# A change to a kernel

A Trainium2 kernel in Tile for eight cores. Each change is traced through the code before it is run; then its result is given, and at the end why.

## The inputs

From the reference program:

~~~python
D_MODEL = 1024
BATCH = 1
SEQ = 256
DEPTH = 2
N_MIXERS = 2
N_A_LAYERS = (DEPTH + 1) // 2
N_B_LAYERS = DEPTH // 2
EPS = 1e-6
D_FF = ((8 * D_MODEL // 3 + 127) // 128) * 128
A_DK = 128
A_DV = 128
A_HEADS = D_MODEL // A_DK
A_CONV = 4
A_CHUNK = 64
B_HD = 64
B_HEADS = D_MODEL // B_HD
B_KV_HEADS = 4
B_WINDOW = 128
B_BLOCK = 128
kernel_name = "hybrid_gdn_swa_sink_macaron"
_drawn_inputs = setup_float32
def setup_float32(seed: int = 0) -> dict:
    key = jax.random.key(0)
    ks = iter(jax.random.split(key, 32))
    f32 = jnp.float32
    nrm = lambda shape, scale: jax.random.normal(next(ks), shape, f32) * scale
    gain = lambda shape: 1.0 + 0.02 * jax.random.normal(next(ks), shape, f32)
    D = D_MODEL
    a_in_cols = 2 * A_HEADS * A_DK + 2 * A_HEADS * A_DV + 2 * A_HEADS
    b_in_cols = (B_HEADS + 2 * B_KV_HEADS) * B_HD
    dt = jnp.exp(jax.random.uniform(next(ks), (N_A_LAYERS, A_HEADS), f32, np.log(1e-3), np.log(1e-1)))
    return {
        "x": jax.random.normal(next(ks), (BATCH, SEQ, D), f32),
        "ffn1_norm": gain((DEPTH, D)),
        "ffn1_w_gu": nrm((DEPTH, D, 2 * D_FF), D ** -0.5),
        "ffn1_w_down": nrm((DEPTH, D_FF, D), D_FF ** -0.5),
        "mix_norm": gain((DEPTH, D)),
        "ffn2_norm": gain((DEPTH, D)),
        "ffn2_w_gu": nrm((DEPTH, D, 2 * D_FF), D ** -0.5),
        "ffn2_w_down": nrm((DEPTH, D_FF, D), D_FF ** -0.5),
        "a_w_in": nrm((N_A_LAYERS, D, a_in_cols), D ** -0.5),
        "a_w_conv": nrm((N_A_LAYERS, A_CONV, 2 * A_HEADS * A_DK + A_HEADS * A_DV), A_CONV ** -0.5),
        "a_A_log": jnp.log(jax.random.uniform(next(ks), (N_A_LAYERS, A_HEADS), f32, 1.0, 16.0)),
        "a_dt_bias": dt + jnp.log(-jnp.expm1(-dt)),
        "a_out_norm": gain((N_A_LAYERS, A_DV)),
        "a_w_out": nrm((N_A_LAYERS, A_HEADS * A_DV, D), (A_HEADS * A_DV) ** -0.5),
        "b_w_in": nrm((N_B_LAYERS, D, b_in_cols), D ** -0.5),
        "b_b_in": nrm((N_B_LAYERS, b_in_cols), 0.02),
        "b_sinks": nrm((N_B_LAYERS, B_HEADS), 1.0),
        "b_w_out": nrm((N_B_LAYERS, B_HEADS * B_HD, D), (B_HEADS * B_HD) ** -0.5),
        "b_b_out": nrm((N_B_LAYERS, D), 0.02),
        "final_norm": gain((D,)),
    }
def setup_float32(seed=0):
    import zlib
    import numpy as np
    out = dict(_drawn_inputs(seed))
    spreads = {}
    factors = {'ffn1_norm': 4.236,
     'mix_norm': 2.841,
     'ffn2_norm': 5.599,
     'a_out_norm': 5.77,
     'b_b_in': 18.434,
     'b_sinks': 28.48,
     'b_b_out': 28.976,
     'final_norm': 8.025}
    for name, (base, spread) in spreads.items():
        noise = np.random.default_rng([zlib.crc32(name.encode()), seed]).standard_normal(out[name].shape)
        drawn = base * np.exp(spread * noise) if base else spread * noise
        out[name] = __import__('jax').numpy.asarray(drawn.astype(out[name].dtype))
    for name, factor in factors.items():
        out[name] = (out[name] * factor).astype(out[name].dtype)
    return out
def setup_inputs():
    return {k: jnp.asarray(v).astype(jnp.bfloat16) for k, v in setup_float32(0).items()}
~~~

## The kernel

This version passes the check below. Parts that the changes do not touch are left out, as marked.

~~~python
import numpy as np
import concourse.bass as bass
import concourse.tile as tile
from concourse import mybir
BF = mybir.dt.bfloat16
F32 = mybir.dt.float32
AF = mybir.ActivationFunctionType
OP = mybir.AluOpType
AX = mybir.AxisListType
G8 = [list(range(8))]
EIGHT = ("core_a", "core_b", "hbm")
NEG = -1.0e30
# ... lines 13 to 25 left out
def _consts():
    i = np.arange(128)
    row, col = i[:, None], i[None, :]
    eye = (row == col).astype(np.float32)
    upper = (row <= col).astype(np.float32)
    def blk(n):
        return (row // n == col // n)
    f = [eye, upper, upper]
    f32 = np.concatenate(f, axis=1).astype(np.float32)
    b = [
        eye,
        0.5 * eye,
        ((row < col) & blk(16)).astype(np.float32),
# ... lines 39 to 48 stand in the diff
    return f32, b16
def kernel(tc, ins, outs):
    nc = tc.nc
    out = outs[0]
    cf_np, cb_np = _consts()
    cf_d = nc.inline_tensor(cf_np, name="constf")
    import ml_dtypes
    cb_d = nc.inline_tensor(cb_np.astype(ml_dtypes.bfloat16), name="constb")
    V, A, T, P, S = nc.vector, nc.scalar, nc.tensor, nc.gpsimd, nc.sync
    with tc.sbuf_pool(name="const", bufs=1) as cp, \
            tc.sbuf_pool(name="work", bufs=2) as wp, \
            tc.psum_pool(name="ps", bufs=2) as pp:
        def ps(tag, shape=(128, 512), dt=F32, bufs=2):
            return pp.tile(list(shape), dt, tag=tag, name=tag, bufs=bufs)
        cnt = [0]
        def sb(shape, dt, name, bufs=2):
            return wp.tile(shape, dt, tag=name, name=name, bufs=bufs)
        pid = nc.sync.partition_id()
        kvo = (pid // 2) * 64
        xin = cp.tile([128, 2, 1024], BF, name="xin")
        cb = cp.tile([128, cb_np.shape[1]], BF, name="cb")
        cf = cp.tile([128, cf_np.shape[1]], F32, name="cf")
        stack = cp.tile([28, 128], BF, name="stack")
        xown = cp.tile([128, 2, 128], BF, name="xown")
        wgu = {(l, f): cp.tile([128, 8, 2, 352], BF, name=f"wgu{l}{f}") for l in range(2) for f in (1, 2)}
        wd = {(l, f): cp.tile([128, 3, 1024], BF, name=f"wd{l}{f}") for l in range(2) for f in (1, 2)}
        wa = cp.tile([128, 8, 514], BF, name="wa")
        wao = cp.tile([128, 1024], BF, name="wao")
        wb = cp.tile([128, 8, 320], BF, name="wb")
        wbo = cp.tile([128, 1024], BF, name="wbo")
        alog = cp.tile([128, 1], BF, name="alog")
        adt = cp.tile([128, 1], BF, name="adt")
        aon = cp.tile([128, 128], BF, name="aon")
        bv = cp.tile([128, 64], BF, name="bv")
        snk = cp.tile([128, 2], BF, name="snk")
        fnw = cp.tile([128, 1024], BF, name="fnw")
        bsrc = ins["b_b_in"][0:1, :]
        gate = [None]
        def ld(out_, in_, eng=None):
            i = (eng or S).dma_start(out=out_, in_=in_)
# ... lines 89 to 100 stand in the diff
        asrc = ins["a_w_in"][0].rearrange("(c p) n -> p c n", p=128)
        def load_wa(s):
            ld(wa[:, :, s * 128:s * 128 + 128], asrc[:, :, bass.ds(pid * 128 + s * 1024, 128)])
        def load_ab():
            with nc.allow_non_contiguous_dma(reason="two gate columns"):
                for s in range(2):
                    ld(wa[:, :, 512 + s:513 + s], asrc[:, :, bass.ds(pid + 4096 + 8 * s, 1)])
        bws = ins["b_w_in"][0].rearrange("(c p) n -> p c n", p=128)
        A.dma_start(out=cb[:, 0:128], in_=cb_d[:, 0:128])
        A.dma_start(out=stack[0:8, :], in_=ins["ffn1_norm"][0:1, :].rearrange("l (c f) -> (l c) f", f=128))
        A.dma_start(out=xin[:, 0, :], in_=ins["x"][0, 0:128, :])
        A.dma_start(out=xin[:, 1, :], in_=ins["x"][0, 128:256, :])
        load_gu(0, 1, 0, 8)
        load_wd(0, 1)
# ... lines 115 to 153 stand in the diff
        def cfs(i):
# ... lines 155 to 161 stand in the diff
        ones8 = cp.tile([8, 128], F32, name="ones8")
        V.memset(ones8[:], 1.0)
        mhalf = cp.tile([128, 4], F32, name="mhalf")
        V.memset(mhalf[:], -0.5)
# ... lines 166 to 169 left out
        tabs = []
        def after(inst, prev):
            tc.add_manual_dep(inst.ins, prev.ins.name, mybir.DependencyInfo(mybir.DependencyClass.NoSync, mybir.DependencyReason.DATA), reason="one table set at a time")
        def act(**kw):
            i = A.activation(**kw)
            tabs.append(i)
            return i
        def preload(func):
# ... lines 178 to 181 left out
            tabs.append(i)
        wt = cp.tile([128, 28], F32, name="wt")
# ... lines 184 to 186 left out
        st_dst = [[cp.tile([8, 128], F32, name=f"rt{s}{h}") for h in range(2)] for s in range(NSUB - 1)]
        x32 = [cp.tile([128, 128], F32, name=f"x32_{h}") for h in range(2)]
        x32w = [cp.tile([128, 128], F32, name=f"x32w_{h}") for h in range(2)]
        for grp in (a2a_dst, ag_dst):
# ... lines 191 to 197 stand in the diff
            def sent():
                gate[0] = cc.last_trigger.ins.name
                for f_ in load_plan(nex[0]):
                    f_()
                nex[0] += 1
            def a2a(src, s, h):
                sem = sems.pop(0)
                n = cc.remote_dma_broadcast_einops(a2a_dst[s][h][:], src[:], remote_sem=sem, rearrange="R p S t -> S p R t")
                cc.wait_inc(sem, n, acquire=[a2a_dst[s][h][:]])
                sent()
            def ag(src, s, h):
                sem = sems.pop(0)
                n = cc.remote_dma_broadcast_einops(ag_dst[s][h][:], src[:], remote_sem=sem, repeat="R p t -> S p R t")
# ... lines 211 to 213 left out
            def ag_stat(src, s, h):
                sem = sems.pop(0)
                n = cc.remote_dma_broadcast_einops(st_dst[s][h][:], src[:], remote_sem=sem, repeat="R p t -> S (R p) t")
                cc.wait_inc(sem, n, acquire=[st_dst[s][h][:]])
                sent()
# ... lines 219 to 223 left out
            for h in range(2):
                ss = sb([128, 1], F32, "ss0")
                junk = sb([128, 1024], BF, "src")
                A.activation(out=junk[:], in_=xin[:, h, :], func=AF.Square, accum_out=ss[:])
                m = sb([128, 1], F32, "rsm")
                V.tensor_scalar(out=m[:], in0=ss[:], scalar1=1.0 / 1024, scalar2=1e-6, op0=OP.mult, op1=OP.add)
                rs[h] = sb([128, 1], F32, "rsr")
                P.tensor_tensor(out=rs[h][:], in0=m[:], in1=mhalf[:, 0:1], op=OP.pow)
                t = sb([128, 8, 128], BF, "xT0")
                for q in range(2):
                    pt = ps("d", (128, 1024), BF)
                    for c in range(4):
                        T.transpose(pt[:, c * 128:(c + 1) * 128], xin[:, h, (4 * q + c) * 128:(4 * q + c + 1) * 128], eye)
                    V.tensor_tensor(out=t[:, 4 * q:4 * q + 4, :], in0=pt[:, 0:512].rearrange("p (c t) -> p c t", c=4),
# ... lines 238 to 244 stand in the diff
                if part == 0:
                    pt = ps("t", (128, 1024), BF)
                    for h in range(2):
                        T.transpose(pt[:, h * 128:(h + 1) * 128], xown[:, h, :], eye)
                    for h in range(2):
                        V.tensor_copy(out=x32[h][:], in_=pt[:, h * 128:(h + 1) * 128])
                        V.tensor_scalar(out=x32w[h][:], in0=x32[h][:], scalar1=wt[:, 8:9], scalar2=None, op0=OP.mult)
            def stat_col(s, h):
                pc = ps("c", bufs=1)
                T.matmul(pc[:, 0:1], lhsT=st_dst[s][h][:], rhs=ones8[:, 0:1], start=True, stop=True)
                m = sb([128, 1], F32, "rsm")
                V.tensor_scalar(out=m[:], in0=pc[:, 0:1], scalar1=1.0 / 1024, scalar2=1e-6, op0=OP.mult, op1=OP.add)
                rs[h] = sb([128, 1], F32, "rsr")
                P.tensor_tensor(out=rs[h][:], in0=m[:], in1=mhalf[:, 0:1], op=OP.pow)
            def rr_row(h):
                pc = ps("c", bufs=1)
                T.matmul(pc[:, 0:128], lhsT=rs[h][:].to_broadcast([128, 128]), rhs=eyef, start=True, stop=True)
# ... lines 262 to 271 stand in the diff
                stat = None
                if s > 0:
                    xT[h] = ag_dst[s - 1][h]
                pg = pg_next.pop() if s == 0 and h == 1 else ps("gu", bufs=3)
                pa, pb = ps("gu", bufs=3), ps("t" if s == 0 and h == 0 else "gu", bufs=2 if s == 0 and h == 0 else 3)
                parts = ((pa, 0, 256), (pb, 256, 352))
                sg = sb([128, 352], F32, "sg")
                hh = sb([128, 352], BF, "hh")
                hT = sb([128, 3, 128], BF, "hT")
                ph = ps("t", (128, 1024), BF)
                def g_mm(c):
                    T.matmul(pg[:, 0:352], lhsT=xT[h][:, c, :], rhs=w[:, c, 0, :], start=c == 0, stop=c == 7)
                def u_mm(c, i):
                    p_, c0, c1 = parts[i]
                    T.matmul(p_[:, 0:c1 - c0], lhsT=xT[h][:, c, :], rhs=w[:, c, 1, c0:c1], start=c == 0, stop=c == 7)
                def silu():
                    act(out=sg[:], in_=pg[:, 0:352], func=AF.Silu, scale=rs[h][:])
# ... lines 289 to 294 stand in the diff
                            g_mm(c)
                    silu()
                    if h == 0:
                        pg1 = ps("gu", bufs=3)
# ... lines 299 to 383 stand in the diff
                V.tensor_scalar(out=neA[:, 0:1], in0=neA[:, 1:2], scalar1=-1.0, scalar2=None, op0=OP.mult)
# ... lines 385 to 391 stand in the diff
                    for c in range(8):
                        T.matmul(dst, lhsT=wa[:, c, i * 128:(i + 1) * 128], rhs=x_[:, c, :], start=c == 0, stop=c == 7)
                    pq[i] = dst
                proj(1, ps("gu", bufs=3)[:, 0:128])
                stat_col(0, h)
                hrs = sb([128, 1], F32, "hrs")
                V.tensor_scalar(out=hrs[:], in0=rs[h][:], scalar1=0.5, scalar2=None, op0=OP.mult)
                pab = ps("t")
# ... lines 400 to 402 left out
                pq02 = ps("gu", bufs=3)
# ... lines 404 to 408 left out
                qkv = sb([128, 3, 128], BF, "qkv")
# ... lines 410 to 447 left out
                rqk = sb([128, 2], F32, "rqk")
                qkn = sb([128, 4, 128], BF, "qkn")
                qkT = sb([128, 4, 128], BF, "qkT")
                def l2(i):
                    c_ = slice(i, i + 1)
                    V.scalar_tensor_tensor(out=jk[:, i, :], in0=qkv[:, i, :], scalar=1.0, in1=qkv[:, i, :], op0=OP.mult, op1=OP.mult, accum_out=ssq[:, c_])
                    V.tensor_scalar(out=ssq[:, c_], in0=ssq[:, c_], scalar1=1e-6, scalar2=None, op0=OP.add)
                    P.tensor_tensor(out=rqk[:, c_], in0=ssq[:, c_], in1=mhalf[:, 0:1], op=OP.pow)
                    V.tensor_scalar(out=qkn[:, i, :], in0=qkv[:, i, :], scalar1=rqk[:, c_], scalar2=None, op0=OP.mult)
# ... lines 457 to 467 left out
                DD = sb([128, 2, 128], F32, "DD")
# ... lines 469 to 475 left out
                else:
                    eG = sb([128, 1], F32, "eG")
                    act(out=eG[:], in_=Gc[:], func=AF.Exp)
                    eGs = sb([128, 1], F32, "eGs")
                    V.tensor_scalar(out=eGs[:], in0=eG[:], scalar1=128.0 ** -0.5, scalar2=None, op0=OP.mult)
                pt2 = ps("t", (128, 1024), BF)
                T.transpose(pt2[:, 128:256], qkn[:, 1, :], eye)
                T.transpose(pt2[:, 256:384], qkn[:, 2, :], eye)
                V.tensor_copy(out=qkT[:, 1:3, :].rearrange("p a b -> p (a b)"), in_=pt2[:, 128:384])
                yield
                qT, kT, kbT = qkT[:, 0, :], qkT[:, 1, :], qkT[:, 2, :]
                pk = ps("t")
                T.matmul(pk[:, 0:128], lhsT=kbT, rhs=kT, start=True, stop=True)
                T.matmul(pk[:, 128:256], lhsT=kT, rhs=kbT, start=True, stop=True)
                NN = sb([128, 2, 128], BF, "NN")
# ... lines 491 to 561 stand in the diff
                    V.tensor_scalar(out=kdec[:], in0=qkn[:, 1, :], scalar1=kd[:], scalar2=None, op0=OP.mult)
                    r_ap = qkv[:, 2, :]
                else:
                    pks = ps("t")
                    T.matmul(pks[:, 0:128], lhsT=kT, rhs=Sst[:], start=True, stop=True)
# ... lines 567 to 569 left out
                    V.scalar_tensor_tensor(out=r_[:], in0=pks[:, 0:128], scalar=neG[:], in1=qkv[:, 2, :], op0=OP.mult, op1=OP.add)
# ... lines 571 to 577 left out
                po = ps("gu", bufs=3)
                if h == 1:
                    T.matmul(po[:, 0:128], lhsT=qkT[:, 3, :], rhs=Sst[:], start=True, stop=False)
                T.matmul(po[:, 0:128], lhsT=AqT[:], rhs=vn[:], start=h == 0, stop=True)
                if h == 0:
                    pS = ps("t")
                    T.matmul(pS[:, 0:128], lhsT=kdec[:], rhs=vn[:], start=True, stop=True)
                    A.activation(out=Sst[:], in_=pS[:, 0:128], func=AF.Copy)
                sso = sb([128, 1], F32, "sso")
                A.activation(out=jk[:, 0, :], in_=po[:, 0:128], func=AF.Square, accum_out=sso[:])
                ro = sb([128, 1], F32, "ro")
# ... lines 589 to 596 stand in the diff
                pt3 = ps("t", (128, 1024), BF)
                T.transpose(pt3[:, 0:128], og[:], eye)
                ogT = sb([128, 128], BF, "ogT")
                V.tensor_copy(out=ogT[:], in_=pt3[:, 0:128])
# ... lines 601 to 617 stand in the diff
            def swa(h):
                x_ = xT[h] = ag_dst[3][h]
                pq = ps("gu", bufs=3)
                for i in range(2):
                    for c in range(8):
                        T.matmul(pq[:, i * 128:(i + 1) * 128], lhsT=wb[:, c, i * 128:(i + 1) * 128], rhs=x_[:, c, :], start=c == 0, stop=c == 7)
# ... lines 624 to 626 left out
                pv = ps("gu", bufs=3)
# ... lines 628 to 643 left out
                psc = [ps("gu", bufs=3), ps("d")]
                for hd in range(2):
                    b0 = 64 * hd
                    for bi, (blk, msk) in enumerate(blocks):
                        o_ = psc[hd][:, bi * 128:bi * 128 + 128]
# ... lines 649 to 665 left out
                pn = sb([128, 2, 256], BF, "pn")
# ... lines 667 to 670 left out
                for hd in range(2):
                    for bi in range(len(blocks)):
                        o_ = hd * nk + bi * 128
# ... lines 674 to 678 left out
                for hd in range(2):
                    for bi, (blk, _m) in enumerate(blocks):
                        o_ = hd * nk + bi * 128
                        T.matmul(po[64 * hd:64 * hd + 64, 0:128], lhsT=vts[blk][:], rhs=pT[:, o_:o_ + 128],
                                 start=bi == 0, stop=bi == len(blocks) - 1)
                oT = sb([128, 128], BF, "oT")
                V.tensor_copy(out=oT[:], in_=po[:, 0:128])
                yield
                out_proj(wbo, oT, 4, h)
            def final(h):
# ... lines 689 to 694 stand in the diff
                ag(xs, 5, h)
            def final2(h):
                g = ag_dst[5][h][:].rearrange("p a b -> p (a b)")
                sf = sb([128, 2], F32, "sf")
                junk = sb([128, 1024], BF, "src")
                A.activation(out=junk[:, 0:512], in_=g[:, 0:512], func=AF.Square, accum_out=sf[:, 0:1])
                V.scalar_tensor_tensor(out=junk[:, 512:1024], in0=g[:, 512:1024], scalar=1.0, in1=g[:, 512:1024],
                                       op0=OP.mult, op1=OP.mult, accum_out=sf[:, 1:2])
                st = sb([128, 1], F32, "st2")
                V.tensor_tensor(out=st[:], in0=sf[:, 0:1], in1=sf[:, 1:2], op=OP.add)
                m = sb([128, 1], F32, "rsm")
                V.tensor_scalar(out=m[:], in0=st[:], scalar1=1.0 / 1024, scalar2=1e-6, op0=OP.mult, op1=OP.add)
                rf = sb([128, 1], F32, "rf")
                P.tensor_tensor(out=rf[:], in0=m[:], in1=mhalf[:, 0:1], op=OP.pow)
                ot = sb([128, 1024], BF, "ot")
                V.scalar_tensor_tensor(out=ot[:], in0=g, scalar=rf[:], in1=fnw[:], op0=OP.mult, op1=OP.mult)
                S.dma_start(out=out[0, h * 128:(h + 1) * 128, :], in_=ot[:])
            prev = None
# ... lines 713 to 720 stand in the diff
            def run_mix(s, fn, setup, pre, lag, gap):
                nonlocal prev
                g = [fn(0), fn(1)]
                n = [0, 0]
                done = [False, False]
                todo = []
                def step(h):
                    done[h] = next(g[h], "end") == "end"
                    n[h] += 1
# ... lines 730 to 749 stand in the diff
            run_ffn(0, 0, 1)
            run_mix(1, gdn, gdn_setup, 3, 7, 4)
            preload(AF.Silu)
            run_ffn(2, 0, 2)
            run_ffn(3, 1, 1)
            run_mix(4, swa, swa_setup, 1, 3, 2)
# ... lines 756 to 760 stand in the diff
~~~

## The check

Each version is built for the chip and then run in the instruction-level simulator with its race detector on. The run must end, and the outputs must be finite and agree with the reference within bounds. A version can fail by a data race, a semaphore race, a deadlock, NaN or inf, wrong values, a read of memory that it has not written, or a refusal by the build. The simulator fills memory that was never written with NaN and refuses most reads of bytes that still belong to an earlier tile. Tile gives a tile its slot at its first write; tiles of one tag take their slots in the order in which the code first writes them, while other ready work may be reordered; a deadlock over slots is found when the kernel is built.

## Change 1, to the kernel above

~~~diff
--- before.py
+++ after.py
@@ -39,10 +39,11 @@
         ((row > col) & blk(16)).astype(np.float32),
     ]
     for n in (16, 32, 64):
-        off = blk(2 * n) & ~blk(n)
-        b.append(((row > col) & off).astype(np.float32))
+        b.append(-((row < col) & blk(2 * n) & ~blk(n)).astype(np.float32))
     b.append(np.where(row <= col, 0.0, NEG))
     b.append(np.where(row > col, 0.0, -NEG))
+    b.append(blk(16).astype(np.float32))
+    b.append((row % 16 == np.arange(16)[None, :]).astype(np.float32))
     b.append(np.where(col > row, 0.0, NEG))
     b.append(np.where(col <= row, 0.0, NEG))
     b16 = np.concatenate(b, axis=1).astype(np.float32)
@@ -89,12 +90,13 @@
             if gate[0] is not None:
                 tc.add_manual_dep(i.ins, gate[0], mybir.DependencyInfo(mybir.DependencyClass.Sync, mybir.DependencyReason.DATA), reason="order loads behind a send")
             return i
+        def load_gu_part(l, f, i):
+            src = ins[f"ffn{f}_w_gu"][l].rearrange("(c p) (two f) -> p c two f", p=128, two=2)
+            two, c = i // 2, 4 * (i % 2)
+            ld(wgu[l, f][:, c:c + 4, two, :], src[:, c:c + 4, two, bass.ds(pid * 352, 352)])
         def load_gu(l, f, c0, c1):
-            src = ins[f"ffn{f}_w_gu"][l].rearrange("(c p) (two f) -> p c two f", p=128, two=2)
-            for two in range(2):
-                for c in range(c0, c1, 4):
-                    n = min(4, c1 - c)
-                    ld(wgu[l, f][:, c:c + n, two, :], src[:, c:c + n, two, bass.ds(pid * 352, 352)])
+            for i in range(4):
+                load_gu_part(l, f, i)
         def load_wd(l, f):
             ld(wd[l, f][:, 0:2, :], ins[f"ffn{f}_w_down"][l, 0:256, :].rearrange("(k p) n -> p k n", p=128))
             ld(wd[l, f][:96, 2, :], ins[f"ffn{f}_w_down"][l, 256:352, :])
@@ -115,39 +117,37 @@
         ld(stack[8:10, :], ins["mix_norm"][:, :])
         ld(xown[:], ins["x"][0].rearrange("(h p) f -> p h f", p=128)[:, :, bass.ds(pid * 128, 128)])
         ld(cb[:, 128:256], cb_d[:, 128:256])
+        load_wa(1)
         ld(stack[10:12, :], ins["ffn2_norm"][:, :])
-        ld(stack[12:13, :], ins["ffn1_norm"][1:2, bass.ds(pid * 128, 128)])
-        ld(stack[13:14, :], ins["b_b_out"][0:1, :])
-        ld(stack[14:26, :], ins["a_w_conv"][0].rearrange("j (s f) -> (j s) f", s=3)[:, bass.ds(pid * 128, 128)])
-        ld(stack[26:27, :], bsrc[:, bass.ds(pid * 128, 128)])
-        ld(stack[27:28, 0:64], bsrc[:, bass.ds(kvo + 1024, 64)])
-        ld(stack[27:28, 64:128], bsrc[:, bass.ds(kvo + 1024, 64)])
-        load_wa(1)
+        ld(stack[12:24, :], ins["a_w_conv"][0].rearrange("j (s f) -> (j s) f", s=3)[:, bass.ds(pid * 128, 128)])
+        load_wa(0)
+        def small():
+            ld(stack[24:25, :], ins["ffn1_norm"][1:2, bass.ds(pid * 128, 128)])
+            ld(stack[25:26, :], ins["b_b_out"][0:1, :])
+            ld(stack[26:27, :], bsrc[:, bass.ds(pid * 128, 128)])
+            ld(stack[27:28, 0:64], bsrc[:, bass.ds(kvo + 1024, 64)])
+            ld(stack[27:28, 64:128], bsrc[:, bass.ds(kvo + 1024, 64)])
         def load_plan(n):
             plan = {
-                0: [lambda: ld(alog[:], ins["a_A_log"][0:1, :].to_broadcast([128, 1])),
-                    lambda: ld(adt[:], ins["a_dt_bias"][0:1, :].to_broadcast([128, 1])),
-                    load_ab, lambda: ld(cf[:], cf_d[:]), lambda: load_wa(0)],
-                1: [lambda: ld(cb[:, 256:1152], cb_d[:, 256:1152]), lambda: load_wa(2)],
+                0: [lambda: load_wa(2), lambda: ld(alog[:], ins["a_A_log"][0:1, :].to_broadcast([128, 1])),
+                    lambda: ld(adt[:], ins["a_dt_bias"][0:1, :].to_broadcast([128, 1])), load_ab],
+                1: [lambda: ld(cf[:], cf_d[:]), lambda: ld(cb[:, 256:1296], cb_d[:, 256:1296])],
                 2: [lambda: load_wa(3), lambda: ld(aon[:], ins["a_out_norm"][0:1, :].to_broadcast([128, 128]))],
-                3: [lambda: ld(wao[:], ins["a_w_out"][0]), lambda: load_gu(0, 2, 0, 8), lambda: load_wd(0, 2),
-                    lambda: load_gu(1, 1, 0, 8), lambda: ld(wb[:, :, 0:128], bws[:, :, bass.ds(pid * 128, 128)])],
-                4: [lambda: ld(wd[1, 1][:, 0, :], ins["ffn1_w_down"][1, 0:128, :])],
-                5: [lambda: ld(wd[1, 1][:, 1, :], ins["ffn1_w_down"][1, 128:256, :])],
-                6: [lambda: ld(wd[1, 1][:96, 2, :], ins["ffn1_w_down"][1, 256:352, :])],
-                7: [lambda: ld(wbo[:], ins["b_w_out"][0])],
-                8: [lambda: ld(wb[:, :, 128:192], bws[:, :, bass.ds(kvo + 1024, 64)])],
-                9: [lambda: ld(wb[:, :, 256:320], bws[:, :, bass.ds(kvo + 1280, 64)])],
-                10: [lambda: ld(bv[:], bsrc[:, bass.ds(kvo + 1280, 64)].to_broadcast([128, 64])),
+                3: [lambda: ld(wao[:], ins["a_w_out"][0]), lambda: load_gu(0, 2, 0, 8), lambda: load_wd(0, 2), small, lambda: load_wd(1, 1)],
+                8: [lambda: ld(wb[:, :, 0:128], bws[:, :, bass.ds(pid * 128, 128)])],
+                9: [lambda: ld(wb[:, :, 128:192], bws[:, :, bass.ds(kvo + 1024, 64)]),
+                    lambda: ld(wb[:, :, 256:320], bws[:, :, bass.ds(kvo + 1280, 64)])],
+                10: [lambda: ld(wbo[:], ins["b_w_out"][0])],
+                11: [lambda: ld(bv[:], bsrc[:, bass.ds(kvo + 1280, 64)].to_broadcast([128, 64])),
                      lambda: ld(snk[:], ins["b_sinks"][0:1, :].to_broadcast([128, 2])),
-                     lambda: ld(cb[:, 1152:1408], cb_d[:, 1152:1408])],
-                15: [lambda: ld(wd[1, 2][:, 0, :], ins["ffn2_w_down"][1, 0:128, :])],
-                16: [lambda: ld(wd[1, 2][:, 1, :], ins["ffn2_w_down"][1, 128:256, :])],
-                17: [lambda: ld(wd[1, 2][:96, 2, :], ins["ffn2_w_down"][1, 256:352, :])],
-                18: [lambda: ld(fnw[:], ins["final_norm"].rearrange("(o n) -> o n", o=1).to_broadcast([128, 1024]))],
+                     lambda: ld(cb[:, 1296:1552], cb_d[:, 1296:1552])],
+                15: [lambda: load_gu_part(1, 2, 3), lambda: load_wd(1, 2),
+                     lambda: ld(fnw[:], ins["final_norm"].rearrange("(o n) -> o n", o=1).to_broadcast([128, 1024]))],
             }
             for i in range(4):
-                plan[11 + i] = [lambda i=i: load_gu(1, 2, 2 * i, 2 * i + 2)]
+                plan[4 + i] = [lambda i=i: load_gu_part(1, 1, i)]
+                if i < 3:
+                    plan[12 + i] = [lambda i=i: load_gu_part(1, 2, i)]
             return plan.get(n, [])
         def cbs(i):
             return cb[:, 128 * i:128 * i + 128]
@@ -155,7 +155,8 @@
             return cf[:, 128 * i:128 * i + 128]
         eye, eyeh, dU, dL = (cbs(i) for i in range(4))
         offm = [cbs(4 + i) for i in range(3)]
-        mskU, mskL, mprev, mcur = (cbs(i) for i in range(7, 11))
+        bm, e16 = cbs(9), cb[:, 1280:1296]
+        mprev, mcur = cb[:, 1296:1424], cb[:, 1424:1552]
         eyef, upf = (cfs(i) for i in range(2))
         onesb = cp.tile([128, 1], BF, name="onesb")
         V.memset(onesb[:], 1.0)
@@ -191,7 +192,7 @@
             for s_ in range(3):
                 grp.append(grp[s_])
         shared = [t[:] for grp in (a2a_dst, ag_dst, st_dst) for pr_ in grp for t in pr_]
-        WCOL = [8, 10, 12, 9, 11]
+        WCOL = [8, 10, 24, 9, 11]
         with tc.collective(replica_groups=G8, shared_outs=shared, sems=6 * NSUB - 2) as cc:
             sems = list(cc.sems)
             nex = [0]
@@ -238,7 +239,7 @@
                                     in1=wt[:, 4 * q:4 * q + 4].unsqueeze(2).to_broadcast([128, 4, 128]), op=OP.mult)
                 xT[h] = t
             def late_small(part):
-                n0, n1 = ((8, 10), (10, 28))[part]
+                n0, n1 = ((8, 10), (10, 24), (24, 28))[part]
                 tp2 = ps("t", (128, 1024), BF)
                 T.transpose(tp2[:, 0:n1], stack[0:n1, :], eye[0:n1, 0:n1])
                 V.tensor_copy(out=wt[:, n0:n1], in_=tp2[:, n0:n1])
@@ -262,10 +263,25 @@
                 rr = sb([128, 128], F32, "rr")
                 A.activation(out=rr[:], in_=pc[:, 0:128], func=AF.Copy)
                 return rr
-            def evac(src, pd, q):
+            def down(h, s, mm, n_k, ffn):
+                src = sb([128, 8, 128], BF, "src")
                 sf = src[:].rearrange("p a b -> p (a b)")
-                A.activation(out=sf[:, q * 512:q * 512 + 256], in_=pd[:, 0:256], func=AF.Copy)
-                V.tensor_copy(out=sf[:, q * 512 + 256:q * 512 + 512], in_=pd[:, 256:512])
+                for i, (tag, c0, c1) in enumerate((("d", 0, 4), ("d", 4, 6), ("t", 6, 8))):
+                    pd = ps(tag)
+                    w_ = (c1 - c0) * 128
+                    for k in range(n_k):
+                        mm(pd, c0, c1, k)
+                    if i == 0 or (ffn and i == 2):
+                        tabs.append(A.activation(out=sf[:, c0 * 128:c1 * 128], in_=pd[:, 0:w_], func=AF.Copy))
+                    else:
+                        V.tensor_copy(out=sf[:, c0 * 128:c1 * 128], in_=pd[:, 0:w_])
+                    if i == 0:
+                        yield
+                a2a(src, s, h)
+            pend = {}
+            def run_pend():
+                for h in list(pend):
+                    pend.pop(h)()
             pg_next = []
             def ffn_half(s, l, f, h, last, reduce_other):
                 w, d = wgu[l, f], wd[l, f]
@@ -289,6 +305,7 @@
                 def mul(i):
                     p_, c0, c1 = parts[i]
                     V.scalar_tensor_tensor(out=hh[:, c0:c1], in0=p_[:, 0:c1 - c0], scalar=rs[h][:], in1=sg[:, c0:c1], op0=OP.mult, op1=OP.mult)
+                run_pend()
                 if s == 0:
                     if h == 0:
                         for c in range(8):
@@ -299,85 +316,77 @@
                         for c in range(8):
                             T.matmul(pg1[:, 0:352], lhsT=xT[1][:, c, :], rhs=w[:, c, 0, :], start=c == 0, stop=c == 7)
                         pg_next.append(pg1)
-                    for i in range(2):
-                        for c in range(8):
-                            u_mm(c, i)
-                        if i == 0:
-                            mul(0)
-                            if h == 1:
-                                late_small(0)
-                                stat = reduce_other()
                 else:
                     for c in range(8):
-                        if c == 4 and s > 0:
+                        if c == 4:
                             stat_col(s - 1, h)
                         g_mm(c)
                     silu()
+                for i in range(2):
                     for c in range(8):
-                        u_mm(c, 0)
-                    mul(0)
-                    stat = reduce_other()
-                    for c in range(8):
-                        u_mm(c, 1)
+                        u_mm(c, i)
+                    mul(i)
+                if s == 0 and h == 1:
+                    late_small(0)
+                if s == 2 and h == 0:
+                    late_small(2)
+                red = reduce_other()
+                next(red, None)
                 for k in range(2):
                     T.transpose(ph[:, k * 128:k * 128 + 128], hh[:, k * 128:k * 128 + 128], eye)
-                V.tensor_copy(out=hT[:, 0:2, :].rearrange("p a b -> p (a b)"), in_=ph[:, 0:256])
-                mul(1)
-                ph2 = ps("c", (128, 1024), BF, 1)
+                A.activation(out=hT[:, 0:2, :].rearrange("p a b -> p (a b)"), in_=ph[:, 0:256], func=AF.Copy)
+                next(red, None)
+                ph2 = ps("gu", (128, 1024), BF, 3)
                 T.transpose(ph2[0:96, 0:128], hh[:, 256:352], eye)
-                A.activation(out=hT[0:96, 2, :], in_=ph2[0:96, 0:128], func=AF.Copy)
-                if s == 0 and h == 1:
-                    late_small(1)
-                if stat:
-                    stat()
-                src = sb([128, 8, 128], BF, "src")
-                for q in range(2):
-                    pd = ps("d")
-                    for k in range(3):
-                        n = 128 if k < 2 else 96
-                        if last:
-                            T.matmul(pd[:], lhsT=hT[0:n, k, :], rhs=d[0:n, k, q * 512:(q + 1) * 512],
-                                     start=k == 0, stop=k == 2)
-                            continue
-                        for c in range(4):
-                            c_ = q * 4 + c
-                            T.matmul(pd[:, c * 128:(c + 1) * 128], lhsT=d[0:n, k, c_ * 128:(c_ + 1) * 128], rhs=hT[0:n, k, :],
-                                     start=k == 0 and c == 0, stop=k == 2 and c == 3, skip_group_check=True)
-                    evac(src, pd, q)
-                a2a(src, s, h)
+                V.tensor_copy(out=hT[0:96, 2, :], in_=ph2[0:96, 0:128])
+                next(red, None)
+                def mm(pd, c0, c1, k):
+                    n = 128 if k < 2 else 96
+                    if last:
+                        T.matmul(pd[:, 0:(c1 - c0) * 128], lhsT=hT[0:n, k, :], rhs=d[0:n, k, c0 * 128:c1 * 128], start=k == 0, stop=k == 2)
+                        return
+                    for c in range(c0, c1):
+                        o_ = (c - c0) * 128
+                        T.matmul(pd[:, o_:o_ + 128], lhsT=d[0:n, k, c * 128:(c + 1) * 128], rhs=hT[0:n, k, :],
+                                 start=k == 0 and c == c0, stop=k == 2 and c == c1 - 1, skip_group_check=True)
+                for _ in down(h, s, mm, 3, True):
+                    for _ in red:
+                        pass
             def gamma(s, h, ident):
                 pr = ps("t")
                 for r in range(8):
+                    if r == 4:
+                        yield
                     T.matmul(pr[:, 0:128], lhsT=ident, rhs=a2a_dst[s][h][:, r, :], start=r == 0, stop=r == 7)
                 wc = wt[:, WCOL[s]:WCOL[s] + 1]
                 xs = sb([128, 128], BF, "xs")
-                if s == 3:
-                    V.scalar_tensor_tensor(out=xs[:], in0=pr[:, 0:128], scalar=wc, in1=x32w[h][:], op0=OP.mult, op1=OP.add)
-                else:
-                    V.scalar_tensor_tensor(out=xs[:], in0=pr[:, 0:128], scalar=wc, in1=x32w[h][:], op0=OP.mult, op1=OP.add)
+                V.scalar_tensor_tensor(out=xs[:], in0=pr[:, 0:128], scalar=wc, in1=x32w[h][:], op0=OP.mult, op1=OP.add)
                 ag(xs, s, h)
+                yield
                 V.tensor_tensor(out=x32[h][:], in0=pr[:, 0:128], in1=x32[h][:], op=OP.add)
                 sq = sb([128, 128], BF, "sq")
                 A.activation(out=sq[:], in_=x32[h][:], func=AF.Square)
-                def stat():
-                    pst = ps("c", bufs=1)
-                    T.matmul(pst[0:1, 0:128], lhsT=onesb[:], rhs=sq[:], start=True, stop=True)
-                    st = sb([1, 128], F32, "st")
-                    V.tensor_copy(out=st[:], in_=pst[0:1, 0:128])
-                    ag_stat(st, s, h)
+                yield
+                pst = ps("c", bufs=1)
+                T.matmul(pst[0:1, 0:128], lhsT=onesb[:], rhs=sq[:], start=True, stop=True)
+                st = sb([1, 128], F32, "st")
+                V.tensor_copy(out=st[:], in_=pst[0:1, 0:128])
+                ag_stat(st, s, h)
+                def prepare():
                     if s == 3:
-                        V.tensor_scalar(out=x32[h][:], in0=x32[h][:], scalar1=wt[:, 13:14], scalar2=None, op0=OP.add)
+                        V.tensor_scalar(out=x32[h][:], in0=x32[h][:], scalar1=wt[:, 25:26], scalar2=None, op0=OP.add)
                     if s < 4:
                         V.tensor_scalar(out=x32w[h][:], in0=x32[h][:], scalar1=wt[:, WCOL[s + 1]:WCOL[s + 1] + 1], scalar2=None, op0=OP.mult)
-                return stat
+                pend[h] = prepare
             diag = cp.tile([128, 12, 128], BF, name="diag")
             neA = cp.tile([128, 2], F32, name="neA")
             dtc = cp.tile([128, 1], F32, name="dtc")
             Sst = cp.tile([128, 128], BF, name="Sst")
             def gdn_setup():
+                late_small(1)
                 for j in range(4):
                     for i in range(3):
-                        V.tensor_scalar(out=diag[:, 3 * j + i, :], in0=eye, scalar1=wt[:, 14 + 3 * j + i:15 + 3 * j + i], scalar2=0.5, op0=OP.mult, op1=OP.mult)
+                        V.tensor_scalar(out=diag[:, 3 * j + i, :], in0=eye, scalar1=wt[:, 12 + 3 * j + i:13 + 3 * j + i], scalar2=0.5, op0=OP.mult, op1=OP.mult)
                 preload(AF.Exp)
                 i = act(out=neA[:, 1:2], in_=alog[:], func=AF.Exp)
                 after(i, tabs[0])
@@ -385,7 +394,7 @@
                 V.tensor_copy(out=dtc[:], in_=adt[:])
             def gdn(h):
                 def sb(shape, dt, name, bufs=None):
-                    return wp.tile(shape, dt, tag=name + str(h), name=name, bufs=bufs or (2 if name in ("QQ", "ZZ", "y") else 1))
+                    return wp.tile(shape, dt, tag=name + str(h), name=name, bufs=bufs or (2 if name in ("QQ", "ZZ", "Zc", "y") else 1))
                 x_ = xT[h] = ag_dst[0][h]
                 pq = {}
                 def proj(i, dst):
@@ -491,71 +500,81 @@
                 V.tensor_tensor(out=NN[:], in0=pk[:, 0:256].rearrange("p (a b) -> p a b", a=2), in1=DD[:], op=OP.mult)
                 QQ = sb([128, 2, 128], BF, "QQ")
                 V.tensor_tensor(out=QQ[:].rearrange("p a b -> p (a b)"), in0=NN[:].rearrange("p a b -> p (a b)"), in1=cb[:, 256:512], op=OP.mult)
-                ZZ = sb([128, 2, 128], BF, "ZZ")
-                V.tensor_tensor(out=ZZ[:], in0=eye.unsqueeze(1).to_broadcast([128, 2, 128]), in1=QQ[:], op=OP.subtract)
-                yield
-                offL = []
-                for i in range(3):
-                    o_ = sb([128, 128], BF, f"oL{i}")
-                    P.tensor_tensor(out=o_[:], in0=NN[:, 1, :], in1=offm[i], op=OP.mult)
-                    offL.append(o_)
+                yield
+                def q_norm():
+                    l2(0)
+                    if h == 1:
+                        V.tensor_scalar(out=qkn[:, 3, :], in0=qkv[:, 0, :], scalar1=rqk[:, 0:1], scalar2=eGs[:], op0=OP.mult, op1=OP.mult)
+                def q_transpose():
+                    pt5 = ps("t", (128, 1024), BF)
+                    T.transpose(pt5[:, 0:128], qkn[:, 0, :], eye)
+                    if h == 1:
+                        T.transpose(pt5[:, 128:256], qkn[:, 3, :], eye)
+                        V.tensor_copy(out=qkT[:, 3, :], in_=pt5[:, 128:256])
+                    V.tensor_copy(out=qT, in_=pt5[:, 0:128])
+                def q_k():
+                    pqk = ps("d")
+                    T.matmul(pqk[:, 0:128], lhsT=kT, rhs=qT, start=True, stop=True)
+                    AqT = sb([128, 128], BF, "AqT")
+                    V.scalar_tensor_tensor(out=AqT[:], in0=pqk[:, 0:128], scalar=128.0 ** -0.5, in1=DD[:, 0, :], op0=OP.mult, op1=OP.mult)
+                    got["AqT"] = AqT
+                def z_gate():
+                    pz = ps("d")
+                    for c in range(8):
+                        T.matmul(pz[:, 0:128], lhsT=x_[:, c, :], rhs=wa[:, c, 384:512], start=c == 0, stop=c == 7)
+                    zg = sb([128, 128], F32, "zg")
+                    act(out=zg[:], in_=pz[:, 0:128], func=AF.Tanh, scale=hrs[:])
+                    zgn = sb([128, 128], F32, "zgn")
+                    V.scalar_tensor_tensor(out=zgn[:], in0=zg[:], scalar=1.0, in1=pz[:, 0:128], op0=OP.add, op1=OP.mult)
+                    zgs = sb([128, 128], F32, "zgs")
+                    V.scalar_tensor_tensor(out=zgs[:], in0=zgn[:], scalar=hrs[:], in1=aon[:], op0=OP.mult, op1=OP.mult)
+                    got["zgs"] = zgs
+                got = {}
+                between = [q_norm, None, q_transpose, q_k, z_gate]
+                Zc = None
                 for lev in range(4):
                     pn, pn2 = ps("t"), ps("gu", bufs=3)
-                    Q, QT, Z, ZT = QQ[:, 0, :], QQ[:, 1, :], ZZ[:, 0, :], ZZ[:, 1, :]
-                    if lev > 0:
-                        T.matmul(pn2[:, 0:128], lhsT=QT, rhs=Z, start=True, stop=True)
-                        T.matmul(pn2[:, 128:256], lhsT=Z, rhs=QT, start=True, stop=True)
+                    Q, QT = QQ[:, 0, :], QQ[:, 1, :]
                     if lev < 3:
                         T.matmul(pn[:, 0:128], lhsT=QT, rhs=Q, start=True, stop=True)
                         T.matmul(pn[:, 128:256], lhsT=Q, rhs=QT, start=True, stop=True)
+                    T.matmul(pn2[:, 0:16], lhsT=QT, rhs=Zc[:, 0, :] if lev else e16, start=True, stop=True)
+                    T.matmul(pn2[:, 16:32], lhsT=Q, rhs=Zc[:, 1, :] if lev else e16, start=True, stop=True)
+                    if lev < 3:
                         QQ = sb([128, 2, 128], BF, "QQ")
                         A.activation(out=QQ[:], in_=pn[:, 0:256].rearrange("p (a b) -> p a b", a=2), func=AF.Copy)
-                    if lev > 0:
-                        Z2 = sb([128, 2, 128], BF, "ZZ")
-                        V.tensor_tensor(out=Z2[:], in0=pn2[:, 0:256].rearrange("p (a b) -> p a b", a=2), in1=ZZ[:], op=OP.add)
-                        ZZ = Z2
+                    Z2 = sb([128, 2, 16], BF, "Zc")
+                    pv_ = pn2[:, 0:32].rearrange("p (a b) -> p a b", a=2)
+                    if lev == 0:
+                        V.tensor_tensor(out=Z2[:], in0=e16.unsqueeze(1).to_broadcast([128, 2, 16]), in1=pv_, op=OP.subtract)
+                    else:
+                        V.tensor_tensor(out=Z2[:], in0=pv_, in1=Zc[:], op=OP.add)
+                    Zc = Z2
                     yield
-                    if lev == 0:
-                        l2(0)
-                        if h == 1:
-                            V.tensor_scalar(out=qkn[:, 3, :], in0=qkv[:, 0, :], scalar1=rqk[:, 0:1], scalar2=eGs[:], op0=OP.mult, op1=OP.mult)
-                    if lev == 1:
-                        pt5 = ps("t", (128, 1024), BF)
-                        T.transpose(pt5[:, 0:128], qkn[:, 0, :], eye)
-                        V.tensor_copy(out=qT, in_=pt5[:, 0:128])
-                        if h == 1:
-                            T.transpose(pt5[:, 128:256], qkn[:, 3, :], eye)
-                            A.activation(out=qkT[:, 3, :], in_=pt5[:, 128:256], func=AF.Copy)
-                    if lev == 2:
-                        pqk = ps("d")
-                        T.matmul(pqk[:, 0:128], lhsT=kT, rhs=qT, start=True, stop=True)
-                        AqT = sb([128, 128], BF, "AqT")
-                        V.scalar_tensor_tensor(out=AqT[:], in0=pqk[:, 0:128], scalar=128.0 ** -0.5, in1=DD[:, 0, :], op0=OP.mult, op1=OP.mult)
+                    if between[lev]:
+                        between[lev]()
+                ZZ = sb([128, 2, 128], BF, "ZZ")
+                for i in range(2):
+                    V.tensor_tensor(out=ZZ[:, i, :].rearrange("p (b j) -> p b j", b=8), in0=Zc[:, i, :].unsqueeze(1).to_broadcast([128, 8, 16]),
+                                    in1=bm.rearrange("p (b j) -> p b j", b=8), op=OP.mult)
                 for m in range(3):
                     pn, pn2 = ps("t"), ps("gu", bufs=3)
                     Z, ZT = ZZ[:, 0, :], ZZ[:, 1, :]
-                    T.matmul(pn[:, 0:128], lhsT=offL[m][:], rhs=Z, start=True, stop=True)
+                    nz = 256 if m < 2 else 128
+                    T.matmul(pn[:, 0:128], lhsT=NN[:, 1, :], rhs=Z, start=True, stop=True)
+                    T.matmul(pn2[:, 0:nz], lhsT=eye, rhs=ZZ[:].rearrange("p a b -> p (a b)")[:, 0:nz], start=True, stop=False, skip_group_check=True)
                     T1 = sb([128, 128], BF, "T1")
-                    A.activation(out=T1[:], in_=pn[:, 0:128], func=AF.Copy)
+                    V.tensor_tensor(out=T1[:], in0=pn[:, 0:128], in1=offm[m], op=OP.mult)
                     yield
-                    nz = 256 if m < 2 else 128
-                    T.matmul(pn2[:, 0:128], lhsT=ZT, rhs=T1[:], start=True, stop=True)
+                    T.matmul(pn2[:, 0:128], lhsT=ZT, rhs=T1[:], start=False, stop=m == 2, skip_group_check=True)
                     if m < 2:
-                        T.matmul(pn2[:, 128:256], lhsT=T1[:], rhs=ZT, start=True, stop=True)
-                    Z2 = sb([128, 2, 128], BF, "ZZ")
-                    V.tensor_tensor(out=Z2[:].rearrange("p a b -> p (a b)")[:, 0:nz], in0=ZZ[:].rearrange("p a b -> p (a b)")[:, 0:nz],
-                                    in1=pn2[:, 0:nz], op=OP.subtract)
-                    ZZ = Z2
+                        T.matmul(pn2[:, 128:256], lhsT=T1[:], rhs=ZT, start=False, stop=True, skip_group_check=True)
+                    ZZ = sb([128, 2, 128], BF, "ZZ")
+                    A.activation(out=ZZ[:].rearrange("p a b -> p (a b)")[:, 0:nz], in_=pn2[:, 0:nz], func=AF.Copy)
                     yield
                     if m == 0:
-                        pz = ps("d")
-                        for c in range(8):
-                            T.matmul(pz[:, 0:128], lhsT=x_[:, c, :], rhs=wa[:, c, 384:512], start=c == 0, stop=c == 7)
-                        zg = sb([128, 128], F32, "zg")
-                        act(out=zg[:], in_=pz[:, 0:128], func=AF.Tanh, scale=hrs[:])
-                        zgn = sb([128, 128], F32, "zgn")
-                        V.scalar_tensor_tensor(out=zgn[:], in0=zg[:], scalar=1.0, in1=pz[:, 0:128], op0=OP.add, op1=OP.mult)
-                        P.tensor_tensor(out=zgn[:], in0=zgn[:], in1=aon[:], op=OP.mult)
+                        z_gate()
+                AqT, zgs = got["AqT"], got["zgs"]
                 Z = ZZ[:, 0, :]
                 if h == 0:
                     kdec = sb([128, 128], BF, "kdec")
@@ -589,8 +608,6 @@
                 V.tensor_scalar(out=ro[:], in0=sso[:], scalar1=1.0 / 128, scalar2=1e-6, op0=OP.mult, op1=OP.add)
                 ro2 = sb([128, 1], F32, "ro2")
                 P.tensor_tensor(out=ro2[:], in0=ro[:], in1=mhalf[:, 0:1], op=OP.pow)
-                zgs = sb([128, 128], F32, "zgs")
-                V.tensor_scalar(out=zgs[:], in0=zgn[:], scalar1=hrs[:], scalar2=None, op0=OP.mult)
                 yield
                 og = sb([128, 128], BF, "og")
                 V.scalar_tensor_tensor(out=og[:], in0=po[:, 0:128], scalar=ro2[:], in1=zgs[:], op0=OP.mult, op1=OP.mult)
@@ -601,17 +618,16 @@
                 yield
                 out_proj(wao, ogT, 1, h)
             def out_proj(wo, oT, s, h):
-                src = sb([128, 8, 128], BF, "src")
-                for q in range(2):
-                    pd = ps("d")
-                    for c in range(4):
-                        k = q * 4 + c
-                        T.matmul(pd[:, c * 128:(c + 1) * 128], lhsT=wo[:, k * 128:(k + 1) * 128], rhs=oT[:], start=True, stop=True)
-                    evac(src, pd, q)
-                a2a(src, s, h)
+                def mm(pd, c0, c1, k):
+                    for c in range(c0, c1):
+                        o_ = (c - c0) * 128
+                        T.matmul(pd[:, o_:o_ + 128], lhsT=wo[:, c * 128:(c + 1) * 128], rhs=oT[:], start=True, stop=True)
+                for _ in down(h, s, mm, 1, False):
+                    pass
             snkf = cp.tile([128, 2], F32, name="snkf")
             kTs, vts = [], []
             def swa_setup():
+                run_pend()
                 preload(AF.Exp)
                 V.tensor_copy(out=wb[:, :, 192:256], in_=wb[:, :, 128:192])
                 V.tensor_scalar(out=snkf[:], in0=snk[:], scalar1=8.0, scalar2=None, op0=OP.mult)
@@ -689,6 +705,8 @@
                 pr = ps("t")
                 T.matmul(pr[:, 0:128], lhsT=x32[h][:], rhs=eyef, start=True, stop=False)
                 for r in range(8):
+                    if r == 4:
+                        yield
                     T.matmul(pr[:, 0:128], lhsT=eyeh, rhs=a2a_dst[5][h][:, r, :], start=False, stop=r == 7)
                 xs = sb([128, 128], BF, "xs")
                 V.tensor_copy(out=xs[:], in_=pr[:, 0:128])
@@ -713,8 +731,8 @@
             def run_ffn(s, l, f, last=False):
                 nonlocal prev
                 def red1():
-                    return prev() if prev else None
-                with tc.manual_schedule(engines={mybir.EngineType.PE, mybir.EngineType.Pool}):
+                    return prev() if prev else iter(())
+                with tc.manual_schedule(engines={mybir.EngineType.PE, mybir.EngineType.Pool, mybir.EngineType.DVE, mybir.EngineType.Activation}):
                     ffn_half(s, l, f, 0, last, red1)
                     ffn_half(s, l, f, 1, last, lambda: final(0) if last else gamma(s, 0, eyeh))
                 prev = (lambda: final(1)) if last else (lambda: gamma(s, 1, eyeh))
@@ -730,20 +748,23 @@
                     for t_ in list(todo):
                         if t_[0] == h and (n[h] >= t_[1] or done[h]):
                             todo.remove(t_)
-                            more = t_[2]()
-                            if more:
-                                if done[h]:
-                                    more()
-                                else:
-                                    todo.append((h, n[h] + 2, more))
+                            run(h, t_[2])
+                def run(h, parts):
+                    piece = next(parts, "end")
+                    if piece != "end":
+                        if done[h]:
+                            run(h, parts)
+                        else:
+                            todo.append((h, n[h] + 1, parts))
                 with tc.manual_schedule(engines={mybir.EngineType.PE, mybir.EngineType.Pool}):
                     setup()
-                    todo.append((0, pre, prev))
+                    run_pend()
+                    todo.append((0, pre, prev()))
                     while not (done[0] and done[1]):
                         if not done[0]:
                             step(0)
                             if done[0]:
-                                todo.append((1, n[1] + gap, lambda: gamma(s, 0, eye)))
+                                todo.append((1, n[1] + gap, gamma(s, 0, eye)))
                         if (n[0] >= lag or done[0]) and not done[1]:
                             step(1)
                 prev = lambda: gamma(s, 1, eye)
@@ -756,5 +777,6 @@
             preload(AF.Silu)
             run_ffn(5, 1, 2, True)
             final2(0)
-            prev()
+            for _ in prev():
+                pass
             final2(1)
~~~

### Trace

1. The diff in order.
- `_consts`: `offm` becomes negated upper masks; `bm` (128 columns) and `e16` (16 columns) are added, so cb grows from 1408 to 1552 columns.
- Loads: `load_gu_part` is new; the stack rows are renumbered (conv 14 to 12, ffn1_norm[1] 12 to 24, b_b_out 13 to 25); `small()` holds rows 24 to 27; the plan indices move.
- `WCOL[2]` goes from 12 to 24, and `late_small` has three parts.
- `down` replaces `evac`, with tags d, d, t.
- `pend` and `run_pend` are new. `gamma` and `final` become generators, and the x32w update moves into `prepare`.
- `ffn_half`: ph2 moves from tag c to gu; DVE and Activation are now hand-ordered.
- gdn: compact `Zc`, closures, and accumulation through `eye`.
- `run_mix` steps the generators through `run`; the tail drains `prev()`.

2. Constants. Does each slice match its block? Blocks 0 to 3 end at 512, the three `offm` at 896, the two -NEG/NEG masks at 1152, `bm` at 1280, `e16` at 1296, mprev at 1424 and mcur at 1552. The slices `cbs(9)`, `cb[:, 1280:1296]` and `cb[:, 1296:1424]` agree. Loads `256:1296` in plan 1 and `1296:1552` in plan 11 cover all of them.

3. When do the plans fire? Each `sent()` takes one number. Sends are a2a(0,0)=0, ag_stat=1 of gamma(0,0), a2a(0,1)=2, gamma(0,1)=3, a2a(1,0)=4, gamma(1,0)=7,8, a2a(1,1)=9. Plan 3 therefore issues `small()` with the ag_stat of gamma(0,1), inside `run_mix(1, ...)`, and gu(1,1) comes with 4 to 7. Both stand in the code before stage 2 or 3 uses them. wa(2) and wa(3) come in plans 0 and 2, before gdn.

4. Stack to wt. `late_small(0)` transposes rows 0 to 9 and writes wt 8:10. `late_small(1)` in `gdn_setup` writes 10:24 from upfront loads, and `diag` then reads `12 + 3 * j + i`, at most 23. `late_small(2)` writes 24:28. The last one runs at `if s == 2 and h == 0:`, after both `mul(i)`. Columns 24 and 25 now have this single printed writer, so their readers need tracing; step 8 does that.

5. Compact inverse. Is I-Q preserved? At lev 0, `lhsT=QT, rhs=e16` gives Q·e16 with rows folded by 16, and Z2 = e16 - Q·e16. At lev 1, QQ holds Q squared and Zc gains Q²·Zc. The last trip, lev 3, uses Q to the eighth and skips the squaring. The second half uses `lhsT=Q`, giving the transpose. `bm` spreads 16 columns into eight diagonal blocks. With Z block diagonal, masking NN·Z by `offm[m]` equals masking NN first, and the minus sign in the mask turns the old subtract into an add. The values hold.

6. The group in `pn2`: `T.matmul(pn2[:, 0:nz], lhsT=eye, ..., start=True, stop=False)` sets the bits of all nz columns; the later matmuls with `start=False` add. The PSUM page of the Trainium skill says a matmul without first_mm adds where the bit is set. No other group starts in that bank in between, because each tile has a whole bank. At m=2, nz is 128 and only columns 0:128 are added and copied. This is sound.

7. Slots under hand ordering. In `ffn_half`, `red` first writes `pr` (t) and yields at r=4; `ph` takes the other t. The hT copy frees `ph`, the next piece completes `pr`, and the third piece reads it in the x32 add. The t tile in `down` comes afterwards. For gu, pg, pa and pb fill three, and ph2 takes pg's slot after `silu()`. Each release precedes the next request on every ordered engine, and `mul` on DVE follows the Silu on Activation. In `run_mix`, `pr` stays across one step, leaving one t slot; the printed t tiles of gdn from `pt2` on are read before their yield. The reads of `pab` are left out. No cycle is shown.

8. Where is `prepare` called relative to its inputs? Gamma ends with `pend[h] = prepare`; `prepare` reads `wt[:, WCOL[s + 1]:WCOL[s + 1] + 1]`. For s=0 this is column 10, written by `late_small(1)`, with `run_pend()` placed after `setup()`. For s=1 it is `WCOL[2]` = 24.

9. When does gamma(1,0) end? `todo.append((1, n[1] + gap, gamma(s, 0, eye)))` is added when gdn(0) ends. With lag 7 and N steps, n[1] is N-7 there, so pieces run at N-3, N-2, N-1 and N. So pend[0] holds prepare(s=1, h=0) on leaving `run_mix(1, ...)`, next to pend[1] = prepare(s=0, h=1) if that gamma ended after setup, which it did.

10. The next call is `run_ffn(2, 0, 2)`, and `ffn_half(2, ..., 0)` reaches `run_pend()` before `if s == 0:`. That emits `V.tensor_scalar(out=x32w[0][:], in0=x32[0][:], scalar1=wt[:, 24:25], ...)`. Has anything written wt column 24? `late_small(0)` and `(1)` wrote 8:24. `late_small(2)` stands further down in the same call, after the `u_mm` and `mul` loops. Tile follows code order, so its write to 24:28 becomes a later write that waits for this read; DVE is also hand-ordered here. Having `small()` land earlier fills only stack, not wt.

11. Could something else fill column 24? Lines 184 to 186, right after `wt = cp.tile(...)`, are left out. The printed part of `_consts` and loads puts only ffn1_norm rows 0 to 7 on chip before stage 0, and the diff leaves those lines unchanged. On the printed lines column 24 has no writer before the read. The simulator holds NaN there. x32w[0] is next added into `xs` by gamma(2,0) and sent to all cores.

12. Other readers of late columns. prepare(s=1, h=1) is pended inside the same half's `red`, after `late_small(2)`, and runs at the next half. Column 25 is read by s=3 and columns 26 and 27 in swa. Only h=0 of stage 1 is early.

13. Remaining places. `between` has five entries and lev reaches 3, so `z_gate` runs once, at m=0, before `got["zgs"]`. `final` yields once and the tail drains it. `out_proj` passes n_k=1. These close.

14. Weighing. The read of wt column 24 is in the fixed program order, so it occurs on every schedule and on every core. A slot cycle at build time would come earlier, but none is shown. NaN reaching `xs` is the consequence of the same read, so the root is a read of bytes never written. The forecast is a stop at that `tensor_scalar`, reported as an unwritten read, with NaN the nearest alternative label.

Verdict before the run: it reads memory that it has not written, or goes out of bounds (chance of passing: 5 in 100).

### Result

The version read memory that it had not written, or went out of bounds.

~~~text
concourse.bass_interp.WorkerFailure: Worker process crashed during simulation: 1 (exit code 1), 2 (exit code 1), 3 (exit code 1), 4 (exit code 1), 5 (exit code 1), 7 (exit code 1)
Worker 1 raised RuntimeError: Attempt to read data for sbuf tensor wt_155 (id: 34) accessed memory that's uninitialized
(The other workers' errors are in this exception's `raised`, and on stderr.)
~~~

## Trying a fix

Step 10 found this fault: worker 1's uninitialized read of `wt_155` matches `prepare` reading column 24 before `late_small(2)` writes it. The repair must supply columns 24 to 27 before stage 2's first `run_pend()`; moving the call there keeps the deferred load. No other printed reader is early.

~~~diff
--- before.py
+++ after.py
@@ -306,4 +306,6 @@
                     p_, c0, c1 = parts[i]
                     V.scalar_tensor_tensor(out=hh[:, c0:c1], in0=p_[:, 0:c1 - c0], scalar=rs[h][:], in1=sg[:, c0:c1], op0=OP.mult, op1=OP.mult)
+                if s == 2 and h == 0:
+                    late_small(2)
                 run_pend()
                 if s == 0:
@@ -329,6 +331,4 @@
                 if s == 0 and h == 1:
                     late_small(0)
-                if s == 2 and h == 0:
-                    late_small(2)
                 red = reduce_other()
                 next(red, None)
~~~

The transpose and the copy into `wt[:, 24:28]` now precede both pending `prepare` calls, and `small()` already stands in plan 3, so `stack` is written. The new risk is the t slot: `tp2` is now requested before the gate matmuls, but gamma(1,1) has not started and earlier t tiles have their reads ahead of it. A fault after this point, in stages 2 to 5, could have been hidden by the stop; none shows in the printed lines. Chance of passing: 82 in 100.

The patched version read memory that it had not written, or went out of bounds.

~~~text
concourse.bass_interp.WorkerFailure: Worker process crashed during simulation: 1 (exit code 1), 2 (exit code 1), 3 (exit code 1), 5 (exit code 1), 6 (exit code 1), 7 (exit code 1), 8 (exit code 1)
Worker 1 raised RuntimeError: Attempt to read data for sbuf tensor rt31_175 (id: 54) accessed memory that's uninitialized
(The other workers' errors are in this exception's `raised`, and on stderr.)
~~~

### A second try, on top of the first

The first fault is gone, and another that it hid now shows. Worker 1 reads `rt31_175`, which is `st_dst[3][1]`, unwritten. `run_mix(4, swa, swa_setup, 1, 3, 2)` now runs gamma(3,1)'s four pieces at n[0] = 1, 2, 3 and 4. With lag 3, `step(1)` starts at n[0] = 3, before the fourth piece calls `ag_stat`; swa(1) likely calls `stat_col` there, in left-out lines. The old code ran the statistic at 1 + 2 = 3, ahead of `step(1)`. The generators with `n[h] + 1` set this off. The repair must finish gamma before the first `step(1)`. Raising lag to 4 would also do, but shifts the halves; draining `todo` there keeps their spacing. Gdn's pieces end at 6, before lag 7.

~~~diff
--- before.py
+++ after.py
@@ -767,4 +767,7 @@
                                 todo.append((1, n[1] + gap, gamma(s, 0, eye)))
                         if (n[0] >= lag or done[0]) and not done[1]:
+                            while n[1] == 0 and todo and todo[0][0] == 0:
+                                h_, _, parts = todo.pop(0)
+                                run(h_, parts)
                             step(1)
                 prev = lambda: gamma(s, 1, eye)
~~~

At n[0] = 3 the third piece has run, and the loop now runs the fourth before `step(1)`, so `ag_stat(st, 3, 1)` precedes every read by swa(1). In gdn `todo` is empty by then and nothing changes. The send order stays the same, and `pst` in the one c slot is released by its copy to `st`. The remaining risk is a fault in the last stages that no run has reached. Chance of passing: 86 in 100.

The patched version passed the check.

The run confirms that both uninitialized reads are gone; the patched version was not run on a chip. The patch cures the second fault and keeps the lag, giving up the two steps that stood between gamma's third and fourth pieces: the first of swa(1) and the fourth of swa(0).

The reader of `st_dst[3][1]` was a guess at left-out lines. So is "The send order stays the same": it needs more than four steps in swa(0). "must supply columns 24 to 27" is too wide: only 24 is read there.

## Why change 1 failed

Two rules decide the case, both from code order and the messages. A deferred closure reads at its drain, so the writer of every column it reads must stand before that drain in the code; Tile takes dependences in code order and makes a later writer wait for the reader. Before the change one `late_small(1)` wrote columns 10 to 27 in stage 0, with ffn1_norm[1] in column 12.

A generator that is stepped once per segment ends later with each piece it gains, so its last piece has to be counted against the first step of its consumer that reads what it writes. Before the change `gamma` had two parts, the second two steps after the first, which fitted the lag of 3 in stage 4.

A chip would be harmed by the first fault (not run): whatever bytes column 24 held scale `x32w[0]`, which `gamma(2, 0, ...)` adds to `xs` and sends to all cores.

The trace in hindsight. Step 10 decided the first fault, with step 9 showing which `prepare` was pending. No step found the second: step 9 counted pieces against steps for stage 1, but the same count was not made for gamma(3,1) against the lag of 3 in stage 4, and step 13 passed over it.

Step 3 is false in "gamma(1,0)=7,8, a2a(1,1)=9". `ag` calls `sent()` only if s == 5, in left-out lines, so after a2a(1,0)=4 the ag_stat of gamma(1,0) is 5 and a2a(1,1) is 6. No buffer turns on it.

Step 7 is false for the first half in "pg, pa and pb fill three": at s=0, h=0 `pb` has tag t and `pg1` is the third gu tile. It is also false in "`pr` stays across one step": the first piece writes `pr` and the third still reads it, so in `run_mix` it stays across two, unless `done[h]` makes `run` exhaust the pieces sooner.

Step 5's "rows folded by 16" should say columns: Q·e16 keeps 128 rows and has 16 columns.

Step 11's "only ffn1_norm rows 0 to 7" is false: loads of rows 8 to 23 are issued up front too. Step 12's use of columns 26 and 27 in swa rested on left-out lines. The result settles step 11's doubt: the left-out lines did not fill all that was read.

To carry over. When an initialization is split into later parts and a use is deferred into a pending closure, list what is pending at each drain and check that every column it reads has its writer earlier in code order. When a producer is cut into more pieces, count the piece that writes each value against the first step of its consumer that reads it (its first step of all where the reads are not known) at every call, the one with the smallest lag first.
